# A change to a kernel

A Trainium2 kernel in raw Bass. Each change is traced through the code before it is run; then its result is given, and at the end why.

## The inputs

From the reference program:

~~~python
D_MODEL = 1024
BATCH = 1
SEQ = 1024
DEPTH = 2
N_HEADS = 8
HEAD_DIM = 64
ATT_WIDTH = N_HEADS * HEAD_DIM
POOL_GROUPS = 4
POOL_WIDTH = D_MODEL - ATT_WIDTH
POOL_GROUP_DIM = POOL_WIDTH // POOL_GROUPS
POOL_WINDOWS = (2, 4, 8, 16)
MIX_WIDTH = ATT_WIDTH + POOL_WIDTH
IN_WIDTH = 3 * ATT_WIDTH + POOL_WIDTH
DILATED_BRANCHES = ((128, 1), (512, 4), (2048, 16))
ROT_DIM = HEAD_DIM // 4
ROPE_THETA = 500000.0
N_EXPERT_GROUPS = 4
EXPERTS_PER_GROUP = 4
N_EXPERTS = N_EXPERT_GROUPS * EXPERTS_PER_GROUP
TOP_K_IN_GROUP = 2
D_EXPERT = D_MODEL // 4
RMS_EPS = 1e-6
NEG_INF = -1e30
kernel_name = "hybrid_dilated_attn_pool_hiermoe"
_drawn_inputs = setup_inputs
def setup_inputs(seed: int = 0) -> dict:
    key = jax.random.key(seed)
    ks = jax.random.split(key, 16)
    f32 = jnp.float32
    nrm = lambda k, shape: jax.random.normal(k, shape, dtype=f32)
    return {
        "x": nrm(ks[0], (BATCH, SEQ, D_MODEL)),
        "norm1_gain": 1.0 + 0.02 * nrm(ks[1], (DEPTH, D_MODEL)),
        "w_in": nrm(ks[2], (DEPTH, D_MODEL, IN_WIDTH)) * D_MODEL ** -0.5,
        "q_norm_gain": 1.0 + 0.02 * nrm(ks[3], (DEPTH, HEAD_DIM)),
        "k_norm_gain": 1.0 + 0.02 * nrm(ks[4], (DEPTH, HEAD_DIM)),
        "w_pool": nrm(ks[5], (DEPTH, POOL_GROUPS, POOL_GROUP_DIM, POOL_GROUP_DIM)) * POOL_GROUP_DIM ** -0.5,
        "pool_scale": 1.0 + 0.02 * nrm(ks[6], (DEPTH, POOL_WIDTH)),
        "w_out": nrm(ks[7], (DEPTH, MIX_WIDTH, D_MODEL)) * MIX_WIDTH ** -0.5,
        "norm2_gain": 1.0 + 0.02 * nrm(ks[8], (DEPTH, D_MODEL)),
        "w_group": nrm(ks[9], (DEPTH, D_MODEL, N_EXPERT_GROUPS)) * D_MODEL ** -0.5,
        "b_group": 0.01 * nrm(ks[10], (DEPTH, N_EXPERT_GROUPS)),
        "w_router": nrm(ks[11], (DEPTH, D_MODEL, N_EXPERTS)) * D_MODEL ** -0.5,
        "b_router": 0.01 * nrm(ks[12], (DEPTH, N_EXPERTS)),
        "w_gate": nrm(ks[13], (DEPTH, N_EXPERTS, D_MODEL, D_EXPERT)) * D_MODEL ** -0.5,
        "w_up": nrm(ks[14], (DEPTH, N_EXPERTS, D_MODEL, D_EXPERT)) * D_MODEL ** -0.5,
        "w_down": nrm(ks[15], (DEPTH, N_EXPERTS, D_EXPERT, D_MODEL)) * D_EXPERT ** -0.5,
    }
def setup_inputs(seed=0):
    import zlib
    import numpy as np
    out = dict(_drawn_inputs(seed))
    spreads = {}
    factors = {'q_norm_gain': 6.743, 'k_norm_gain': 8.0, 'b_group': 2.873, 'b_router': 4.261}
    for name, (base, spread) in spreads.items():
        noise = np.random.default_rng([zlib.crc32(name.encode()), seed]).standard_normal(out[name].shape)
        drawn = base * np.exp(spread * noise) if base else spread * noise
        out[name] = __import__('jax').numpy.asarray(drawn.astype(out[name].dtype))
    for name, factor in factors.items():
        out[name] = (out[name] * factor).astype(out[name].dtype)
    return out
~~~

## The kernel

This version passes the check below. Parts that the changes do not touch are left out, as marked.

~~~python
import math
from contextlib import ExitStack
import numpy as np
import concourse.bass as bass
from concourse import mybir
P = 128
DEPTH, SEQ, D = 2, 1024, 1024
HEADS, HD = 8, 64
ATT = HEADS * HD
NG, GD = 4, 128
POOL_WINDOWS = (2, 4, 8, 16)
BRANCHES = ((128, 1), (512, 4), (2048, 16))
ROT, THETA = HD // 4, 500000.0
EG, EPG = 4, 4
NE, FE = EG * EPG, 256
EPS = 1e-6
NEG = -1e30
T = SEQ // P
K = D // P
PAIRS = HEADS // 2
BLOCKS = (2 * SEQ - NE) // P + NE
ROWS = BLOCKS * P
# ... lines 23 to 26 left out
C_JJ = C_SIN + T * ROT
C_TOK = C_JJ + P
C_DESC = C_TOK + 2 * T
# ... lines 30 to 43 stand in the diff
    row = np.arange(P)[:, None]
    dist = (T - 1) * P + row - np.arange(SEQ)[None, :]
    count = np.zeros(dist.shape, np.int64)
# ... lines 47 to 53 left out
    ang = np.arange(SEQ, dtype=np.float32)[:, None] * inv_freq.astype(np.float32)[None, :]
    cos, sin = np.cos(ang).astype(np.float32), np.sin(ang).astype(np.float32)
    both = np.concatenate([cos, cos], 1), np.concatenate([-sin, sin], 1)
# ... lines 57 to 68 stand in the diff
    f16 = mybir.dt.float16
    f32, i32, bf16, f32r = mybir.dt.float32, mybir.dt.int32, mybir.dt.bfloat16, mybir.dt.float32r
    ALU, ACT, AX = mybir.AluOpType, mybir.ActivationFunctionType, mybir.AxisListType
    ds = bass.ds
    ctx = ExitStack()
    with ctx:
        def sb(name, shape, dt=f32):
            return ctx.enter_context(nc.sbuf_tensor(name, shape, dt))
        def sem(name):
# ... lines 78 to 84 stand in the diff
        AT_U = AT_V + T * ATT
        AT_K = AT_U + NG * (PAD + SEQ)
        AT_Q = AT_K + 4 * SEQ
        big_start = -(-nc.sbuf_base // 32) * 32
        big = sb("big", [P, AT_Q + 4 * SEQ])
# ... lines 90 to 98 left out
        A = sb("arena", [P, 8192])
        cst = sb("cst", [P, C_ALL])
        par_flat = sb("par_flat", [P, DEPTH * NPAR + K])
        par_all = par_flat[:, 0:DEPTH * NPAR].rearrange("p (l n) -> p l n", l=DEPTH)
        par = sb("par", [P, NPAR])
        wr_all = sb("wr_all", [P, DEPTH * K * NR + P])
# ... lines 105 to 113 stand in the diff
        qT = qT_r[:, :].rearrange("p (a s) -> p a s", a=PAIRS)
        kT = kT_r[:, :].rearrange("p (a s) -> p a s", a=PAIRS)
# ... lines 116 to 121 stand in the diff
        w_in_lo = [part(f"w_in_lo{i}", (2 * i + 1) * K * 512, K * 512) for i in range(2)]
        HALF_IN = K * 512 // 2
# ... lines 124 to 129 left out
        AT_E, E_GU, E_ALL = AT_V // 2, K * 2 * FE, K * 2 * FE + 2 * D
        assert AT_E + SLOTS * E_ALL <= AT_Q + 4 * SEQ
        w_gu = [big[:, AT_E + i * E_ALL:AT_E + i * E_ALL + E_GU].rearrange("p (k n) -> p k n", k=K)
# ... lines 133 to 139 stand in the diff
        xs = A[:, 0:D]
        sqz = A[:, 1024:1536].rearrange("p (h c) -> p h c", c=HD)
        rope = A[:, 1536:1792].rearrange("p (a h c) -> p a h c", a=2, h=HEADS)
# ... lines 143 to 152 left out
        prT = ring(3072, SEQ, inner=P)
        pr = ring(5120, SEQ)
        xs2 = ring(2048, D)
# ... lines 156 to 161 stand in the diff
        sg, act = A[:, 4096:4352], A[:, 4352:4608]
        aT = A[:, 4608:4864].rearrange("p (k n) -> p k n", n=P)
        y = ring(4864, D, RING)
# ... lines 165 to 168 left out
        x_ready = sem("x_ready")
        params = sem("params")
# ... lines 171 to 176 left out
        gain_in = sem("gain_in")
# ... lines 178 to 207 left out
        op_done = sem("op_done")
# ... lines 209 to 211 left out
        xt2_done = sem("xt2_done")
        h2T_ready = sem("h2T_ready")
        rt_done = sem("rt_done")
        logits = sem("logits")
        ge_ready = sem("ge_ready")
        ge_exp = sem("ge_exp")
        dm_ready = sem("dm_ready")
        dm_exp = sem("dm_exp")
        onehots = sem("onehots")
        ranks = sem("ranks")
        located = sem("located")
# ... lines 223 to 228 stand in the diff
        gu_done = sem("gu_done")
        silu_done = sem("silu_done")
        a_ready = sem("a_ready")
        a_t_done = sem("a_t_done")
        aT_ready = sem("aT_ready")
        dn_done = sem("dn_done")
        y0_ready = sem("y0_ready")
        y1_ready = sem("y1_ready")
        rows_t = sem("rows_t")
        rows_in = sem("rows_in")
# ... lines 239 to 256 stand in the diff
        class Chain:
            def __init__(self, eng, s):
                self.eng, self.s, self.n = eng, s, 0
            def link(self, ins):
                ins.then_inc(self.s, 1)
                self.n += 1
                self.eng.wait_ge(self.s, self.n)
            def restart(self):
                self.eng.sem_clear(self.s)
                self.n = 0
        def steps(eng, n, body, chain=None, ring=2, sure=0, maybe=None, begun=False):
            if not begun:
                body(0, 0, 0)
            loops = (n - 2) // ring
            for lo, hi in ((0, sure), (sure, loops)):
                if lo == hi:
                    continue
                if maybe and lo == sure:
                    body = maybe
                with eng.Fori(lo, hi) as j:
                    if chain:
                        chain.restart()
                    for i in range(1, ring + 1):
                        body(ring * j + i, i % ring, j + i // ring)
            if chain:
                chain.restart()
            for t in range(1 + ring * loops, n):
                body(t, t % ring, t // ring)
# ... lines 285 to 289 left out
        def first(t):
            return isinstance(t, int) and t == 0
        def last(t, n):
            return isinstance(t, int) and t == n - 1
        def spread(ap, n):
            return ap.unsqueeze(2).to_broadcast([ap.shape[0], ap.shape[1], n])
        places, at = {}, 6656
# ... lines 297 to 303 stand in the diff
        at = 0
        for name, n in (("tmp", 512), ("tmp2", 512), ("OH1", T * NE), ("OH2", T * NE), ("off", T * NE),
# ... lines 306 to 310 left out
        def R(name, inner=None):
            return places[name].rearrange("p (a b) -> p a b", b=inner) if inner else places[name]
# ... lines 313 to 315 left out
        def _(sp):
# ... lines 317 to 328 left out
            sp.wait_ge(s_ms, 2)
            with sp.Fori(0, DEPTH) as l:
                wout = w_out[ds(l, 1), :, :].rearrange("a (k p) n -> p (a k) n", p=P)
                sp.wait_ge(s_par, DEPTH * 4 * 16)
                used = sp.value_load(start_i[0:1, NE:NE + 1], min_val=2 * SEQ // P, max_val=BLOCKS)
                sp.wait_ge(dn_done, upto(l, BLOCKS, used - BLOCKS))
                load_in(l, 1, 2)
# ... lines 336 to 341 stand in the diff
                load_in(l, 3, 3)
                sp.wait_ge(z_done, upto(l, 4 * T, 4 * T - 1))
                for h in range(2):
                    sp.dma_start(w_o[h], wout[:, :, h * 512:(h + 1) * 512]).then_inc(s_wout[h], 16)
# ... lines 346 to 379 left out
        def _(pool):
# ... lines 381 to 390 left out
            for t in range(2, T):
                pool.dma_start(xr[:, t, :], x[0, t * P:(t + 1) * P, :]).then_inc(s_x[t], 16)
            for t in range(1, T):
                pool.wait_ge(s_x[t], 16)
                pool.sem_inc(x_ready, 1)
            pool.dma_start(cst[:, C_MASK:C_ID], consts[:, C_MASK:C_ID]).then_inc(s_mask, 16)
            pool.wait_ge(z_done, upto(0, 4 * T, 5))
            wr = wr_all[:, 0:DEPTH * K * NR].rearrange("p (l k n) -> p l k n", l=DEPTH, k=K)
            for l in range(DEPTH):
# ... lines 400 to 407 stand in the diff
                sA = W[:, 2, :, :].rearrange("p k n -> p (k n)")[:, 0:PAD + SEQ]
                sB = W[:, 2, :, :].rearrange("p k n -> p (k n)")[:, 1280:1280 + PAD + SEQ]
                pool.wait_ge(z_done, upto(l, 4 * T, 4 * T))
                pool.sem_inc(s_passed, 1)
# ... lines 412 to 414 left out
                def pool_group(g):
# ... lines 416 to 429 left out
                    ins = nc.gpsimd.tensor_tensor(out=u[:, PAD:], in0=src[:, PAD:], in1=u[:, PAD:],
# ... lines 431 to 449 left out
                pool.wait_ge(rows_known, upto(l, 1, 1))
                for i in range(2):
                    pool.wait_ge(s_tok[i], (l + 1) * (16 * (T // 2)) + 1)
                    pool.sem_inc(s_passed, 1)
                def load_rows(j, slot, m):
                    if not first(j):
# ... lines 456 to 490 stand in the diff
                                   (b_router, BIAS_R + EG, NE)):
# ... lines 492 to 494 left out
            def square_x(l, t, par_):
                a_.wait_ge(x_ready, upto(l, T, t + 1))
# ... lines 497 to 520 left out
            with a_.Fori(0, DEPTH) as l:
# ... lines 522 to 540 left out
                def in_act(t, par_, h):
# ... lines 542 to 547 left out
                    if h == 0 and last(t, T):
                        in_high(l, 2)
# ... lines 550 to 557 stand in the diff
                    if h and last(t, T):
                        a_.wait_ge(xt_done, upto(l, 2 * T, 2 * T))
# ... lines 560 to 581 left out
                with a_.Fori(0, PAIRS) as p:
# ... lines 583 to 613 left out
                    for h in range(2):
                        a_.wait_ge(at_done, upto(l, 2 * PAIRS, p * 2 + h + 1))
                        sc.activation(attT[:, p, h * 512:(h + 1) * 512], ps[:, 4 + h, :], ACT.Copy).then_inc(at_ev, 1)
                ch.restart()
# ... lines 618 to 623 stand in the diff
                    sc.activation(cat_hi[par_][:, 0:4, :], attT[:, :, ds(t * P, P)], ACT.Copy)
                    sc.activation(cat_hi[par_][:, 4:8, :], poolT[:, :, ds(t * P, P)], ACT.Copy).then_inc(cat_top, 1)
# ... lines 626 to 629 left out
                def out_act(t, par_, m):
# ... lines 631 to 636 left out
                    sc.activation(st[:, 2 + par_:3 + par_], st[:, par_:par_ + 1], ACT.Sqrt,
                                      bias=eps, scale=1.0 / D).then_inc(sd2, 1)
# ... lines 639 to 641 left out
                sc.activation(R("ee"), R("ge"), ACT.Exp).then_inc(ge_exp, 1)
                a_.wait_ge(dm_ready, upto(l, 1, 1))
                sc.activation(R("e2"), R("dm"), ACT.Exp).then_inc(dm_exp, 1)
# ... lines 645 to 655 stand in the diff
                    if not first(t):
                        moe_down(t - 1, *before(slot, m))
                    a_.wait_ge(a_t_done, upto(l, BLOCKS, t + 1))
                    sc.activation(aT, ps[:, 3, 0:FE].rearrange("p (k c) -> p k c", c=P), ACT.Copy).then_inc(aT_ready, 1)
                def maybe_down(t, slot, m):
                    with a_.If(used > t):
                        a_.wait_ge(silu_done, upto(l, BLOCKS, t + 1))
                        a_.wait_ge(aT_ready, upto(l, BLOCKS, t + 1))
# ... lines 664 to 670 stand in the diff
                    with a_.Else():
                        maybe_down(t - 1, *before(slot, m))
                        a_.sem_inc(silu_done, 1)
                        a_.sem_inc(aT_ready, 1)
                a_.wait_ge(routed, upto(l, 1, 1))
                a_.sem_inc(s_passed, 1)
# ... lines 677 to 686 left out
        def _(dve):
            ve = nc.vector
# ... lines 689 to 695 stand in the diff
            def rsqrt(ss, sd, r, tmp, scale):
                ch.link(ve.tensor_scalar(tmp, ss, scale, EPS, ALU.mult, ALU.add))
# ... lines 698 to 702 left out
            def times_gain(dst, gain, banks, waited):
                for h in range(2):
                    ins = ve.tensor_tensor(out=dst[:, 4 * h:4 * h + 4, :],
# ... lines 706 to 708 left out
            def norm_x(l, t, par_):
                dve.wait_ge(sd1, upto(l, T, t + 1))
                r = st[:, 4 + par_:5 + par_]
                rsqrt(st[:, par_:par_ + 1], st[:, 2 + par_:3 + par_], r, st[:, 6:7], 1.0 / D)
                ve.tensor_copy(st[:, ds(128 + t, 1)], r)
                ve.tensor_scalar(xs, xr[:, t, :], r, None, ALU.mult).then_inc(xs_ready, 1)
# ... lines 715 to 719 left out
            def gain1(l, n, par_):
                dve.wait_ge(xt_done, upto(l, 2 * T, n + 1))
                hi, lo = hT_hi[par_], hT_lo[par_]
                for h in range(2):
                    ins = ve.tensor_tensor(out=hi[:, 4 * h:4 * h + 4, :],
                                           in0=ps[:, h, :].rearrange("p (a c) -> p a c", c=P),
                                           in1=spread(par[:, G1 + 4 * h:G1 + 4 * h + 4], P), op=ALU.mult)
                ch.link(ins)
                for k in range(K):
                    ins = ve.scalar_tensor_tensor(out=lo[:, k, :], in0=ps[:, k // 4, (k % 4) * P:(k % 4 + 1) * P],
                                                  scalar=par[:, G1 + k:G1 + k + 1], in1=hi[:, k, :].bitcast(f32),
                                                  op0=ALU.mult, op1=ALU.subtract)
                ins.then_inc(hT_ready, 1)
            def in_low(l, i):
                raw = raw_in[i].rearrange("p k n -> p (k n)")
                for g in range(2):
                    c = slice(g * HALF_IN, (g + 1) * HALF_IN)
                    dve.wait_ge(win_top, upto(l, 8, 2 * i + g + 1))
                    ve.tensor_tensor(out=w_in_lo[i % 2][:, c], in0=raw[:, c],
                                     in1=w_in_hi[i % 2][:, c].bitcast(f32), op=ALU.subtract).then_inc(win_split, 1)
# ... lines 740 to 756 left out
            def norm_qk(l, t, par_, h):
                n = h * T + t
                dve.wait_ge(sqz_done, upto(l, 2 * T, n + 1))
                ch.link(ve.tensor_reduce(st[:, 16:24], sqz, AX.X, ALU.add))
                ch.link(ve.tensor_scalar(st[:, 16:24], st[:, 16:24], 1.0 / HD, EPS, ALU.mult, ALU.add))
                dve.sem_inc(var_ready, 1)
                dve.wait_ge(sdz, upto(l, 2 * T, n + 1))
                r, tmp, var = st[:, 48:56], st[:, 96:104], st[:, 16:24]
                scale = HD ** -0.5 if h == 0 else 1.0
                ch.link(ve.reciprocal(r, st[:, 32:40]))
                ch.link(ve.tensor_tensor(out=tmp, in0=var, in1=r, op=ALU.mult))
                ch.link(ve.tensor_tensor(out=tmp, in0=tmp, in1=r, op=ALU.mult))
                ch.link(ve.tensor_scalar(tmp, tmp, -0.5 * scale, 1.5 * scale, ALU.mult, ALU.add))
                ch.link(ve.tensor_tensor(out=r, in0=tmp, in1=r, op=ALU.mult))
                z = zn[par_]
                if not first(t):
                    dve.wait_ge(tqk_done, upto(l, 3 * T, t - 1 if h == 0 else T + 2 * t - 3))
                elif h == 1:
                    dve.wait_ge(tqk_done, upto(l, 3 * T, T - 1))
                ve.tensor_tensor(out=z, in0=ps[:, 2 + 2 * par_, :].rearrange("p (h c) -> p h c", c=HD),
                                 in1=spread(r, HD), op=ALU.mult).then_inc(zqk_free, 1)
                dve.wait_ge(zqk_free, upto(l, 2 * T, n + 1))
                g = par[:, GQK + HD * h:GQK + HD * (h + 1)].unsqueeze(1).to_broadcast([P, HEADS, HD])
                ch.link(ve.tensor_tensor(out=z, in0=z, in1=g, op=ALU.mult))
                half = ROT // 2
                def table(at, lo, n):
                    return cst[:, ds(at + lo + t * ROT, n)].unsqueeze(1).to_broadcast([P, HEADS, n])
                ve.tensor_tensor(out=rope[:, 0, :, :], in0=z[:, :, 0:ROT], in1=table(C_COS, 0, ROT), op=ALU.mult)
                ve.tensor_tensor(out=rope[:, 1, :, 0:half], in0=z[:, :, half:ROT], in1=table(C_SIN, 0, half), op=ALU.mult)
                ch.link(ve.tensor_tensor(out=rope[:, 1, :, half:ROT], in0=z[:, :, 0:half],
                                         in1=table(C_SIN, half, half), op=ALU.mult))
                ve.tensor_tensor(out=z[:, :, 0:ROT], in0=rope[:, 0, :, :], in1=rope[:, 1, :, :], op=ALU.add).then_inc(qk_ready, 1)
# ... lines 789 to 797 left out
            with dve.Fori(0, DEPTH) as l:
# ... lines 799 to 866 left out
                def add_bias(t, par_):
                    dve.wait_ge(rt_done, upto(l, T, t + 1))
                    ve.tensor_tensor(out=R("lg", NR)[:, ds(t, 1), :],
                                         in0=ps[:, 6 + par_, 0:NR].unsqueeze(1),
                                         in1=par[:, BIAS_R:BIAS_R + NR].unsqueeze(1), op=ALU.add).then_inc(logits, 1)
                def gain2(t, par_):
                    dve.wait_ge(xt2_done, upto(l, T, t + 1))
                    times_gain(h2T[par_], par[:, G2:G2 + K], 4, h2T_ready)
                def cat_low(t, par_):
                    dve.wait_ge(cat_top, upto(l, T, t + 1))
                    for c, src in ((0, attT), (4, poolT)):
# ... lines 878 to 884 stand in the diff
                        cat_low(t + 1, 1 - par_)
                    if not first(t):
                        gain2(t - 1, 1 - par_)
                    dve.wait_ge(op_done, upto(l, T, t + 1))
                    ve.tensor_tensor(out=xr[:, t, :], in0=ps[:, 2 * par_:2 * par_ + 2, :].rearrange("p a c -> p (a c)"),
                                         in1=xr[:, t, :], op=ALU.add).then_inc(x_upd, 1)
# ... lines 891 to 904 left out
                def tt(out_, a, b, op):
                    ch.link(ve.tensor_tensor(out=out_, in0=a, in1=b, op=op))
# ... lines 907 to 931 left out
                ve.tensor_tensor(out=R("M"), in0=R("OH1"), in1=R("OH2"), op=ALU.add).then_inc(onehots, 1)
# ... lines 933 to 947 left out
                big = R("tmp")[:, 0:NE * T].rearrange("p (e t) -> p e t", t=T)
                tt(big, spread(R("cnt"), T), cst[:, C_THR:C_THR + T].unsqueeze(1).to_broadcast([P, NE, T]), ALU.is_gt)
                ch.link(ve.tensor_reduce(R("te"), big, AX.X, ALU.add))
                big = R("tmp")[:, 0:NE * NE].rearrange("p (e f) -> p e f", f=NE)
# ... lines 952 to 955 left out
                ch.link(ve.scalar_tensor_tensor(out=base, in0=R("start").unsqueeze(1).to_broadcast([P, T, NE]),
                                                scalar=float(P), in1=off, op0=ALU.mult, op1=ALU.add))
                ch.link(ve.tensor_tensor(out=R("base"), in0=ps[:, 0, 0:T * NE], in1=R("base"), op=ALU.add))
                for k, OH in enumerate(("OH1", "OH2")):
# ... lines 960 to 966 stand in the diff
                ch.link(ve.tensor_reduce(R("blk"), R("tmp", 32), AX.X, ALU.add))
                ch.link(ve.tensor_scalar(R("blk"), R("blk"), -1.0, None, ALU.add))
                tt(R("tmp2", 32), spread(R("blk"), 32), count, ALU.is_equal)
                tt(in_block, R("tmp2", 32), spread(cst[:, C_TOK:C_TOK + 2 * T], 32), ALU.mult)
                ch.link(ve.scalar_tensor_tensor(out=R("posf"), in0=R("blk"), scalar=-float(P), in1=R("posf"),
                                                op0=ALU.mult, op1=ALU.add))
                for k in range(2):
                    ve.tensor_tensor(out=in_row[:, k * T:(k + 1) * T, :], in0=spread(R("posf")[:, k * T:(k + 1) * T], P),
# ... lines 975 to 981 stand in the diff
                big = R("tmp3").rearrange("p (j e) -> p j e", e=NE)
                tt(big, cst[:, C_JJ:C_JJ + 32].unsqueeze(2).to_broadcast([P, 32, NE]),
                   R("start").unsqueeze(1).to_broadcast([P, 32, NE]), ALU.is_ge)
                ch.link(ve.tensor_reduce(R("bef"), big, AX.X, ALU.add))
# ... lines 986 to 1006 stand in the diff
                    with dve.If(used > t):
                        y_evac(t, slot, m)
                        dve.wait_ge(a_ready, upto(l, BLOCKS, t + 1))
                        if not last(t, BLOCKS):
                            dve.wait_ge(xgT_ready, upto(l, BLOCKS, t + 2))
                        dve.wait_ge(y0_ready, upto(l, BLOCKS, t + 1))
                        dve.sem_inc(s_passed, 1)
                    with dve.Else():
                        dve.sem_inc(y0_ready, 1)
                def maybe_dve(t, slot, m):
                    with dve.If(used > t):
                        moe_dve(t, slot, m)
                    with dve.Else():
                        maybe_evac(t - 1, *before(slot, m))
                        if not last(t, BLOCKS):
                            dve.sem_inc(xgT_ready, 1)
                        dve.sem_inc(a_ready, 1)
# ... lines 1024 to 1056 stand in the diff
            te.transpose(ps[:, 7, 0:DEPTH * GQK], par_rows, ident[0:DEPTH * GQK, 0:DEPTH * GQK]).then_inc(rows_t, 1)
            def transposes(bank, srcs):
                for i, src in enumerate(srcs):
                    ins = te.transpose(ps[:, bank + i // 4, (i % 4) * P:(i % 4 + 1) * P], src, ident)
# ... lines 1061 to 1063 left out
            with pe.Fori(0, DEPTH) as l:
# ... lines 1065 to 1067 left out
                def z(par_, i, split):
                    hi = w_in_hi[i].rearrange("p (k n) -> p k n", k=K)
                    lo = w_in_lo[i].rearrange("p (k n) -> p k n", k=K)
                    for k in range(K):
                        if split is not None and k % (K // 2) == 0:
                            pe.wait_ge(win_split, upto(l, 8, 2 * split + k // (K // 2) + 1))
                        for n, (a, b) in enumerate(((hT_hi, hi), (hT_hi, lo), (hT_lo, hi))):
                            ins = te.matmul(ps[:, 2 + 2 * par_ + i, :], a[par_][:, k, :], b[:, k, :],
# ... lines 1076 to 1222 left out
                for k in range(2):
                    pe.wait_ge(located, upto(l, 2, k + 1))
                    for c in range(k * T, (k + 1) * T):
                        ins = te.matmul(ps[:, 2, 0:32], in_row[:, c, :], in_block[:, c, :],
# ... lines 1227 to 1239 left out
                def gate_up(t):
                    at = weights(t)
                    for k in range(K):
                        ins = te.matmul(ps[:, 2, :], xgT[:, k, :], big[:, ds(at + k * 2 * FE, 2 * FE)],
                                        start=k == 0, stop=k == K - 1)
                    ins.then_inc(gu_done, 1)
                def down(t):
                    pe.wait_ge(aT_ready, upto(l, BLOCKS, t + 1))
                    if not first(t):
                        pe.wait_ge(y0_ready, upto(l, BLOCKS, t))
                        pe.wait_ge(y1_ready, upto(l, BLOCKS, t))
                    pe.sem_inc(s_passed, 1)
                    at = weights(t)
                    for h in range(2):
                        for k in range(2):
                            ins = te.matmul(ps[:, 4 + h, :], aT[:, k, :], big[:, ds(at + (E_GU + k * D + 512 * h), 512)],
# ... lines 1256 to 1261 stand in the diff
                    if not first(t):
                        pe.wait_ge(a_ready, upto(l, BLOCKS, t))
                    pe.sem_inc(s_passed, 1)
# ... lines 1265 to 1293 left out
def kernel(**inputs):
    import concourse.bacc as bacc
    from concourse.bass_utils import run_bass_kernel_spmd
    nc = bacc.Bacc("TRN2", target_bir_lowering=False, num_devices=1)
    arrays = {n: np.ascontiguousarray(inputs[n]) for n in _INS}
# ... lines 1299 to 1305 stand in the diff
~~~

## The check

Each version is built for the chip and then run in the instruction-level simulator with its race detector on. The run must end, and the outputs must be finite and agree with the reference within bounds. A version can fail by a data race, a semaphore race, a deadlock, NaN or inf, wrong values, a read of memory that it has not written, or a refusal by the build. The simulator fills memory that was never written with NaN and refuses most reads of bytes that still belong to an earlier tile. The race detector takes semaphore waits and drains, with what follows from them, as order. Queue order serves between TensorE's matmuls and transposes, except in the row-tile case below; on another engine it does not order a compute instruction's write after an earlier compute instruction's read, whatever the distance. It also counts as data races, when nothing orders them, two engines on one PSUM bank and 32-partition quadrant, reads included; two matmuls from different row tiles of one tiling mode into one bank and quadrant; and two Pool instructions in which different Q7 cores both read or both write the same 16 partitions, the cores being counted from each operand's start partition. A wait on an engine's compute instruction covers its earlier compute instructions. Most reads of SBUF or PSUM bytes last written under another tensor's name are refused, padding included.

## Change 1, to the kernel above

~~~diff
--- before.py
+++ after.py
@@ -30,14 +30,16 @@
 C_THR = C_DESC + 4
 C_LT = C_THR + T
 C_INV = C_LT + NE * NE
-C_ALL = C_INV + 16
+C_SPARE = C_INV + 16
+C_ALL = C_SPARE + 32
 G1, G2, PSC = 0, K, 2 * K
 GQK = 2 * K + NG
 BIAS_R = GQK + 2 * HD
 NPAR = BIAS_R + NR
 RING = 3
-GATHS = 4
 SLOTS = 4
+AHEAD = 5
+OUT_ROWS = SEQ + ROWS
 BIAS = BLOCKS
 def shape_constants():
     c = np.zeros((P, C_ALL), np.float32)
@@ -57,12 +59,13 @@
     for at, table in zip((C_COS, C_SIN), both):
         c[:, at:at + T * ROT] = table.reshape(T, P, ROT).transpose(1, 0, 2).reshape(P, T * ROT)
     c[:, C_JJ:C_JJ + P] = np.arange(P)
-    c[:, C_TOK:C_TOK + 2 * T] = np.tile(P * np.arange(T), 2)[None, :] + row
+    c[:, C_TOK:C_TOK + 2 * T] = np.tile(P * np.arange(T), 2)[None, :] + row + 1
     c[:, C_DESC:C_DESC + 4] = 4 - np.arange(4)
     c[:, C_THR:C_THR + T] = np.where(np.arange(T) > 0, P * np.arange(T), -1)
     e = np.arange(NE)
     c[:, C_LT:C_LT + NE * NE] = (e[None, :] < e[:, None]).reshape(-1)
     c[:, C_INV:C_INV + 16] = 1.0 / (1.0 + np.arange(16))
+    c[:, C_SPARE:C_SPARE + 32] = SEQ + 1 + P * np.minimum(np.arange(32), BLOCKS - 1)[None, :] + row
     return c
 def trunk(nc, x, norm1_gain, w_in, q_norm_gain, k_norm_gain, w_pool, pool_scale, w_out,
           norm2_gain, w_group, b_group, w_router, b_router, w_gate, w_up, w_down, consts, out):
@@ -78,7 +81,6 @@
             return ctx.enter_context(nc.semaphore(name))
         ctx.enter_context(nc.allow_non_contiguous_dma(reason="small parameters, once"))
         token_rows = nc.dram_tensor("token_rows", (SEQ, D), f32, kind="Internal").ap()
-        y_table = nc.dram_tensor("y_table", (ROWS, D), f32, kind="Internal").ap()
         xr = sb("x_res", [P, T, D])
         PAD = 16
         AT_V = 4 * K * 512
@@ -105,9 +107,7 @@
         wpool = sb("wpool", [P, NG, GD])
         st = sb("st", [P, 160])
         gate_w = sb("gate_w", [P, 2, T])
-        pos_i = sb("pos_i", [P, 2, T], i32)
         row_tok = sb("row_tok", [P, 32], i32)
-        next_tok = sb("next_tok", [P, RING], i32)
         block_e = sb("block_e", [P, 32], i32)
         start_i = sb("start_i", [P, NE + 1], i32)
         ps = ctx.enter_context(nc.psum_tensor("ps", [P, 8, 512], f32))
@@ -116,6 +116,10 @@
         attT, poolT = qT, kT
         v = v_r[:, :].rearrange("p (t c) -> p t c", t=T)
         u_flat = big[:, AT_U:AT_U + K * 512]
+        gate_bits = xr[:, 0, 0:6 * T].bitcast(i32).rearrange("p (k c) -> p k c", k=3)
+        list_bits = xr[:, 0, 64:160].bitcast(i32).rearrange("p (k b) -> p k b", k=3)
+        list_gate = xr[:, 0, 160:192]
+        row_dst = xr[:, 0, 192:224].bitcast(i32)
         raw_in = [W[:, 1, :, :], W[:, 3, :, :], kT_r.rearrange("p (k n) -> p k n", k=K),
                   u_flat.rearrange("p (k n) -> p k n", k=K)]
         w_in_hi = [part(f"w_in_hi{i}", 2 * i * K * 512, K * 512) for i in range(2)]
@@ -133,7 +137,6 @@
                 for i in range(SLOTS)]
         w_dn = [big[:, AT_E + i * E_ALL + E_GU:AT_E + (i + 1) * E_ALL].rearrange("p (k n) -> p k n", k=2)
                 for i in range(SLOTS)]
-        gath = [big[:, AT_K + 2 * D * i:AT_K + 2 * D * (i + 1)].rearrange("p (k n) -> p k n", k=2) for i in range(GATHS)]
         def ring(at, size, n=2, inner=None):
             r = [A[:, at + size * i:at + size * (i + 1)] for i in range(n)]
             return [a.rearrange("p (k n) -> p k n", n=inner) for a in r] if inner else r
@@ -156,6 +159,7 @@
         h2T = ring(4096, D, inner=P)
         in_row = A[:, 4096:5120].bitcast(f16).rearrange("p (c r) -> p c r", r=P)
         in_block = A[:, 5120:5376].bitcast(f16).rearrange("p (c b) -> p c b", b=32)
+        in_gate = A[:, 5376:6144].bitcast(f16).rearrange("p (c k b) -> p c k b", k=3, b=32)
         junk2 = A[:, 6144:6656].bitcast(bf16)
         xg = ring(0, D, RING)
         xgT = A[:, 3072:4096].rearrange("p (k n) -> p k n", n=P)
@@ -223,6 +227,9 @@
         listed = sem("listed")
         rows_known = sem("rows_known")
         routed = sem("routed")
+        gate_parts = sem("gate_parts")
+        gates_listed = sem("gates_listed")
+        y_whole = sem("y_whole")
         w_loaded = sem("w_loaded")
         xtm_done = sem("xtm_done")
         xgT_ready = sem("xgT_ready")
@@ -239,18 +246,19 @@
         s_passed = sem("s_passed")
         def upto(l, per_layer, n):
             return l * per_layer + n + BIAS
+        def upto_added(l, n):
+            return l * (16 * BLOCKS) + 16 * n
         s_cst, s_x, s_par = sem("s_cst"), [sem(f"s_x{t}") for t in range(T)], sem("s_par")
         s_rows, s_wr = sem("s_rows"), sem("s_wr")
         s_mask = sem("s_mask")
         s_win = [[sem(f"s_win{c}{g}") for g in range(2)] for c in range(4)]
         s_wout = [sem(f"s_wout{c}") for c in range(2)]
-        s_wpool, s_fill = sem("s_wpool"), sem("s_fill")
+        s_wpool = sem("s_wpool")
         s_tok = [sem(f"s_tok{i}") for i in range(2)]
         s_w = [sem(f"s_w{i}") for i in range(SLOTS)]
         s_xg = [sem(f"s_xg{i}") for i in range(RING)]
-        s_y = [sem(f"s_y{i}") for i in range(RING)]
-        s_gath = [sem(f"s_gath{i}") for i in range(GATHS)]
-        s_out = sem("s_out")
+        s_base, s_add = sem("s_base"), sem("s_add")
+        s_again = [sem(f"s_again{t}") for t in range(T)]
         s_ms = sem("s_ms")
         s_dve, s_act, s_pool = sem("s_dve"), sem("s_act"), sem("s_pool")
         USES = [(BLOCKS + RING - 1 - i) // RING for i in range(RING)]
@@ -297,7 +305,8 @@
         for name, n in (("lg", T * NR), ("ge", T * EG), ("ee", T * EG), ("gm", T), ("gs", T), ("pt", T),
                         ("is1", T * 4), ("sm", T), ("goh", T * EG), ("es", T * EPG), ("m1", T), ("oh1", T * 4),
                         ("es2", T * EPG), ("m2", T), ("oh2", T * 4), ("dm", T), ("e2", T), ("rd", T),
-                        ("te", NE), ("start", NE), ("cnt", NE), ("posf", 2 * T), ("blk", 2 * T), ("bef", 32), ("M", T * NE)):
+                        ("te", NE), ("start", NE), ("cnt", NE), ("posf", 2 * T), ("blk", 2 * T), ("bef", 32), ("M", T * NE),
+                        ("parts", 6 * T), ("spare", 32)):
             places[name] = A[:, at:at + n]
             at += n
         assert at <= 8192
@@ -336,6 +345,13 @@
                 sp.wait_ge(pm_done, upto(l, 2 * NG, 0))
                 sp.dma_start(wpool[:, :, :], w_pool[ds(l, 1), :, :, :].rearrange("a g c e -> c (a g) e"))\
                     .then_inc(s_wpool, 16)
+                with sp.If(l > 0):
+                    sp.wait_ge(s_add, upto_added(l, 0))
+                    for t in range(T):
+                        sp.dma_start(xr[:, t, :], out[t * P:(t + 1) * P, :]).then_inc(s_again[t], 16)
+                    for t in range(T):
+                        sp.wait_ge(s_again[t], l * 16)
+                        sp.sem_inc(x_ready, 1)
                 sp.wait_ge(rows_t, 1)
                 sp.wait_ge(x_ready, upto(l, T, T))
                 load_in(l, 2, 1)
@@ -400,8 +416,6 @@
                 for src, at, n in ((w_group, 0, EG), (w_router, EG, NE)):
                     pool.dma_start(wr[:, l, :, at:at + n], src[l, :, :].rearrange("(k p) n -> p k n", p=P))\
                         .then_inc(s_wr, 16)
-            for j in range(2 * SEQ // P, BLOCKS):
-                pool.dma_start(y_table[j * P:(j + 1) * P, :], xr[:, 0, :]).then_inc(s_fill, 16)
             with pool.Fori(0, DEPTH) as l:
                 ch.restart()
                 pool.wait_ge(t_evac, upto(l, 3 * T, 3 * T))
@@ -456,35 +470,32 @@
                         pool.wait_ge(xtm_done, upto(l, BLOCKS, j - RING + 1))
                         pool.wait_ge(s_xg[slot], l * (16 * USES[slot]) + 16 * m)
                         pool.sem_inc(s_passed, 1)
-                    ch.link(nc.gpsimd.tensor_copy(next_tok[:, slot:slot + 1], row_tok[:, ds(j, 1)]))
                     pool.indirect_dma_start(
                         out=xg[slot], out_offset=None, in_=token_rows,
-                        in_offset=bass.IndirectOffsetOnAxis(ap=next_tok[:, slot:slot + 1], axis=0)).then_inc(s_xg[slot], 16)
-                ch.restart()
-                steps(pool, BLOCKS, load_rows, ch, ring=RING)
-                for i in range(RING):
-                    pool.wait_ge(s_y[i], (l + 1) * (16 * USES[i]) + 1)
+                        in_offset=bass.IndirectOffsetOnAxis(ap=row_tok[:, j:j + 1], axis=0)).then_inc(s_xg[slot], 16)
+                def add_rows(j):
+                    pool.wait_ge(y_whole, upto(l, BLOCKS, j + 1))
                     pool.sem_inc(s_passed, 1)
-                for t in range(T):
-                    if t >= GATHS:
-                        pool.wait_ge(x_ready, upto(l + 1, T, t - GATHS + 1))
+                    pool.indirect_dma_start(
+                        out=out, out_offset=bass.IndirectOffsetOnAxis(ap=row_dst[:, j:j + 1], axis=0),
+                        in_=y[j % RING], in_offset=None, compute_op=ALU.add).then_inc(s_add, 16)
+                for j in range(BLOCKS):
+                    load_rows(j, j % RING, j // RING)
+                    if j == 0:
+                        pool.wait_ge(s_base, (l + 1) * (16 * T))
                         pool.sem_inc(s_passed, 1)
-                    for k in range(2):
-                        pool.indirect_dma_start(
-                            out=gath[t % GATHS][:, k, :], out_offset=None,
-                            in_=y_table, in_offset=bass.IndirectOffsetOnAxis(ap=pos_i[:, k, t:t + 1], axis=0),
-                        ).then_inc(s_gath[t % GATHS], 16)
-            for t in range(T):
-                pool.wait_ge(x_ready, upto(DEPTH, T, t + 1))
-                pool.dma_start(out[0, t * P:(t + 1) * P, :], xr[:, t, :]).then_inc(s_out, 16)
-            pool.wait_ge(s_out, 16 * T)
+                    if j >= AHEAD:
+                        add_rows(j - AHEAD)
+                for j in range(BLOCKS - AHEAD, BLOCKS):
+                    add_rows(j)
+            pool.wait_ge(s_add, upto_added(DEPTH, 0))
         @block.scalar
         def _(a_):
             sc = nc.scalar
             for s in (params, q_high_in, k_high_in, win_top, gain_in, sd1, sqz_done, sdz, cat_top, v_copied, u_copied, t_evac, p_ready, pt0_ev, at_ev, sd2,
-                      ge_exp, dm_exp, silu_done, aT_ready, y1_ready):
+                      ge_exp, dm_exp, silu_done, aT_ready, y1_ready, y_whole):
                 a_.sem_inc(s, BIAS)
-            for s in s_y + s_tok:
+            for s in s_tok:
                 a_.sem_inc(s, 1)
             for l in range(DEPTH):
                 for src, at, n in ((q_norm_gain, GQK, HD), (k_norm_gain, GQK + HD, HD), (b_group, BIAS_R, EG),
@@ -550,8 +561,6 @@
                     a_.wait_ge(var_ready, upto(l, 2 * T, n + 1))
                     sc.activation(st[:, 32:40], st[:, 16:24], ACT.Sqrt).then_inc(sdz, 1)
                     if not first(t):
-                        if h == 0:
-                            a_.wait_ge(x_ready, upto(l, T, T))
                         evac_turned(h, t - 1, h)
                         if h:
                             evac_turned(h, t - 1, 2)
@@ -618,6 +627,7 @@
                 def store_tokens(t, par_):
                     a_.wait_ge(xs2_ready, upto(l, T, t + 1))
                     a_.dma_start(token_rows[ds(t * P, P), :], xs2[par_]).then_inc(s_tok[par_], 16)
+                    a_.dma_start(out[ds(t * P, P), :], xr[:, t, :]).then_inc(s_base, 16)
                 def cat_high(t, par_):
                     if not first(t):
                         a_.wait_ge(op_done, upto(l, T, t - 1))
@@ -645,11 +655,13 @@
                 in_high(l + 1, 0)
                 def moe_down(t, slot, m):
                     a_.wait_ge(dn_done, upto(l, BLOCKS, t + 1))
-                    a_.wait_ge(s_y[slot], l * (16 * USES[slot]) + 16 * m + 1)
+                    a_.wait_ge(y_whole, upto(l, BLOCKS, t + 2 - RING))
                     sc.activation(y[slot][:, 512:1024], ps[:, 5, :], ACT.Copy).then_inc(y1_ready, 1)
                     a_.wait_ge(y0_ready, upto(l, BLOCKS, t + 1))
                     a_.wait_ge(y1_ready, upto(l, BLOCKS, t + 1))
-                    a_.dma_start(y_table[ds(t * P, P), :], y[slot]).then_inc(s_y[slot], 16)
+                    if not first(t):
+                        a_.wait_ge(s_add, upto_added(l, t))
+                    a_.sem_inc(y_whole, 1)
                 def moe_act(t, slot, m):
                     a_.wait_ge(gu_done, upto(l, BLOCKS, t + 1))
                     sc.activation(sg, ps[:, 2, 0:FE], ACT.Silu).then_inc(silu_done, 1)
@@ -664,7 +676,7 @@
                         moe_down(t, slot, m)
                     with a_.Else():
                         a_.sem_inc(y1_ready, 1)
-                        a_.sem_inc(s_y[slot], 16)
+                        a_.sem_inc(y_whole, 1)
                 def maybe_act(t, slot, m):
                     with a_.If(used > t):
                         moe_act(t, slot, m)
@@ -689,7 +701,7 @@
             ch = Chain(dve, s_dve)
             for s in (staged, win_split, xs_ready, hT_ready, var_ready, zqk_free, qk_ready, sm_ready, pt1_ev, o_ev,
                       poolT_ready, cat_ready, x_upd, xs2_ready, h2T_ready, logits, ge_ready, dm_ready, onehots, located, rows_known, routed,
-                      xgT_ready, a_ready, y0_ready):
+                      xgT_ready, a_ready, y0_ready, gate_parts):
                 dve.sem_inc(s, BIAS)
             ch.link(ve.memset(wr_all[:, DEPTH * K * NR:], 0.0))
             dve.wait_ge(s_cst, 16)
@@ -878,7 +890,6 @@
                         ins = ve.tensor_tensor(out=cat_lo[par_][:, c:c + 4, :], in0=src[:, :, ds(t * P, P)],
                                                in1=cat_hi[par_][:, c:c + 4, :].bitcast(f32), op=ALU.subtract)
                     ins.then_inc(cat_ready, 1)
-                dve.wait_ge(s_fill, 16 * (BLOCKS - 2 * SEQ // P))
                 cat_low(0, 0)
                 def out_dve(t, par_, m):
                     if not last(t, T):
@@ -960,7 +971,6 @@
                     tt(R("tmp")[:, 0:T * NE], R(OH), R("base"), ALU.mult)
                     ch.link(ve.tensor_reduce(R("posf")[:, k * T:(k + 1) * T],
                                              R("tmp")[:, 0:T * NE].rearrange("p (t e) -> p t e", e=NE), AX.X, ALU.add))
-                ch.link(ve.tensor_copy(pos_i[:, :, :].rearrange("p k t -> p (k t)"), R("posf")))
                 count = cst[:, C_JJ:C_JJ + 32].unsqueeze(1).to_broadcast([P, 2 * T, 32])
                 ch.link(ve.tensor_scalar(R("blk"), R("posf"), 1.0 / P, None, ALU.mult))
                 tt(R("tmp", 32), spread(R("blk"), 32), count, ALU.is_ge)
@@ -975,7 +985,7 @@
                                      in1=cst[:, C_JJ:C_JJ + P].unsqueeze(1).to_broadcast([P, T, P]),
                                      op=ALU.is_equal).then_inc(located, 1)
                 dve.wait_ge(listed, upto(l, 1, 1))
-                ve.tensor_copy(row_tok[:, :], ps[:, 2, 0:32]).then_inc(rows_known, 1)
+                ve.tensor_scalar(row_tok[:, :], ps[:, 2, 0:32], -1.0, 0.0, ALU.add, ALU.max).then_inc(rows_known, 1)
                 ch.link(ve.tensor_copy(start_i[:, 0:NE], R("start")))
                 ch.link(ve.tensor_tensor(out=start_i[:, NE:NE + 1], in0=R("start")[:, NE - 1:NE],
                                          in1=R("te")[:, NE - 1:NE], op=ALU.add))
@@ -986,21 +996,45 @@
                 ve.tensor_scalar(block_e[:, :], R("bef"), -1.0, None, ALU.add).then_inc(routed, 1)
                 dve.wait_ge(routed, upto(l, 1, 1))
                 dve.sem_inc(s_passed, 1)
+                dve.wait_ge(s_base, (l + 1) * (16 * T))
+                dve.sem_inc(s_passed, 1)
+                bits = gate_w[:, :, :].rearrange("p k t -> p (k t)").bitcast(i32)
+                ve.tensor_scalar(gate_bits[:, 0, :], bits, 0x7FF, None, ALU.bitwise_and)
+                ve.tensor_scalar(gate_bits[:, 1, :], bits, 11, 0x7FF, ALU.logical_shift_right, ALU.bitwise_and)
+                ch.link(ve.tensor_scalar(gate_bits[:, 2, :], bits, 22, None, ALU.logical_shift_right))
+                ch.link(ve.tensor_copy(R("parts"), gate_bits[:, :, :].rearrange("p k c -> p (k c)")))
+                parts = R("parts").rearrange("p (k c) -> p k c", k=3)
+                tt(R("tmp3", 32), spread(R("blk"), 32), count, ALU.is_equal)
+                for k in range(3):
+                    ins = ve.tensor_tensor(out=in_gate[:, :, k, :], in0=R("tmp3", 32), in1=spread(parts[:, k, :], 32),
+                                           op=ALU.mult)
+                ins.then_inc(gate_parts, 1)
+                ch.link(ve.tensor_scalar(R("spare"), ps[:, 2, 0:32], 0.0, None, ALU.is_equal))
+                tt(R("spare"), R("spare"), cst[:, C_SPARE:C_SPARE + 32], ALU.mult)
+                ch.link(ve.scalar_tensor_tensor(out=row_dst[:, :], in0=ps[:, 2, 0:32], scalar=-1.0, in1=R("spare"),
+                                                op0=ALU.add, op1=ALU.add))
                 used = dve.value_load(start_i[0:1, NE:NE + 1], min_val=2 * SEQ // P, max_val=BLOCKS)
                 def rows_evac(t):
                     dve.wait_ge(xtm_done, upto(l, BLOCKS, t + 1))
                     times_gain(xgT, par[:, G2:G2 + K], 0, xgT_ready)
                 def y_evac(t, slot, m):
                     dve.wait_ge(dn_done, upto(l, BLOCKS, t + 1))
-                    dve.wait_ge(s_y[slot], l * (16 * USES[slot]) + 16 * m + 1)
+                    dve.wait_ge(y_whole, upto(l, BLOCKS, t + 2 - RING))
                     ve.tensor_copy(y[slot][:, 0:512], ps[:, 4, :]).then_inc(y0_ready, 1)
                 in_low(l + 1, 0)
                 rows_evac(0)
+                dve.wait_ge(gates_listed, upto(l, 1, 1))
+                ch.link(ve.tensor_copy(list_bits[:, :, :].rearrange("p k b -> p (k b)"), ps[:, 7, 0:96]))
+                ch.link(ve.scalar_tensor_tensor(out=list_bits[:, 1, :], in0=list_bits[:, 2, :], scalar=11,
+                                                in1=list_bits[:, 1, :], op0=ALU.logical_shift_left, op1=ALU.bitwise_or))
+                ch.link(ve.scalar_tensor_tensor(out=list_gate[:, :].bitcast(i32), in0=list_bits[:, 1, :], scalar=11,
+                                                in1=list_bits[:, 0, :], op0=ALU.logical_shift_left, op1=ALU.bitwise_or))
                 def moe_dve(t, slot, m):
                     if not last(t, BLOCKS):
                         rows_evac(t + 1)
                     dve.wait_ge(silu_done, upto(l, BLOCKS, t + 1))
-                    ve.tensor_tensor(out=act, in0=ps[:, 2, FE:2 * FE], in1=sg, op=ALU.mult).then_inc(a_ready, 1)
+                    ve.scalar_tensor_tensor(out=act, in0=ps[:, 2, FE:2 * FE], scalar=list_gate[:, ds(t, 1)], in1=sg,
+                                            op0=ALU.mult, op1=ALU.mult).then_inc(a_ready, 1)
                     if not first(t):
                         y_evac(t - 1, *before(slot, m))
                 def maybe_evac(t, slot, m):
@@ -1024,33 +1058,21 @@
                 steps(dve, BLOCKS, moe_dve, ring=RING, sure=SURE, maybe=maybe_dve)
                 maybe_evac(BLOCKS - 1, (BLOCKS - 1) % RING, (BLOCKS - 1) // RING)
                 ch.restart()
-                for t in range(T):
-                    b = t % GATHS
-                    dve.wait_ge(s_gath[b], l * (16 * 2 * (T // GATHS)) + 32 * (t // GATHS + 1))
-                    ch.link(ve.scalar_tensor_tensor(out=xr[:, t, :], in0=gath[b][:, 0, :], scalar=gate_w[:, 0, t:t + 1],
-                                                    in1=xr[:, t, :], op0=ALU.mult, op1=ALU.add))
-                    ve.scalar_tensor_tensor(out=xr[:, t, :], in0=gath[b][:, 1, :], scalar=gate_w[:, 1, t:t + 1],
-                                                in1=xr[:, t, :], op0=ALU.mult, op1=ALU.add).then_inc(x_ready, 1)
-                    if t in (0, 1, 3, 5):
-                        with dve.If(l < DEPTH - 1):
-                            if t == 0:
-                                norm_x(l + 1, 0, 0)
-                                dve.wait_ge(gain_in, upto(l + 1, 1, 1))
-                                gain1(l + 1, 0, 0)
-                                in_low(l + 1, 1)
-                            if t == 1:
-                                norm_x(l + 1, 1, 1)
-                            if t == 3:
-                                gain1(l + 1, 1, 1)
-                            if t == 5:
-                                dve.wait_ge(params, upto(l + 1, 1, 1))
-                                norm_qk(l + 1, 0, 0, 0)
-                        ch.restart()
+                with dve.If(l < DEPTH - 1):
+                    norm_x(l + 1, 0, 0)
+                    dve.wait_ge(gain_in, upto(l + 1, 1, 1))
+                    gain1(l + 1, 0, 0)
+                    in_low(l + 1, 1)
+                    norm_x(l + 1, 1, 1)
+                    gain1(l + 1, 1, 1)
+                    dve.wait_ge(params, upto(l + 1, 1, 1))
+                    norm_qk(l + 1, 0, 0, 0)
+                ch.restart()
         @block.tensor
         def _(pe):
             te = nc.tensor
             for s in (xt_done, z_done, tqk_done, s_done, pt0_done, pt1_done, pv_done, at_done, pm_done,
-                      op_done, xt2_done, rt_done, ranks, listed, xtm_done, gu_done, a_t_done, dn_done):
+                      op_done, xt2_done, rt_done, ranks, listed, gates_listed, xtm_done, gu_done, a_t_done, dn_done):
                 pe.sem_inc(s, BIAS)
             pe.wait_ge(s_cst, 16)
             pe.wait_ge(s_rows, 3 * 16)
@@ -1256,6 +1278,11 @@
                                             start=k == 0, stop=k == 1)
                     ins.then_inc(dn_done, 1)
                 xtm(0, 0, 0)
+                pe.wait_ge(gate_parts, upto(l, 1, 1))
+                for c in range(2 * T):
+                    ins = te.matmul(ps[:, 7, 0:96], in_row[:, c, :], in_gate[:, c, :, :].rearrange("p k b -> p (k b)"),
+                                    start=c == 0, stop=c == 2 * T - 1)
+                ins.then_inc(gates_listed, 1)
                 used = pe.value_load(start_i[0:1, NE:NE + 1], min_val=2 * SEQ // P, max_val=BLOCKS)
                 def moe_pe(t, slot, m):
                     pe.wait_ge(xgT_ready, upto(l, BLOCKS, t + 1))
@@ -1299,7 +1326,7 @@
     arrays["consts"] = shape_constants()
     args = [nc.dram_tensor(f"in_{n}", a.shape, mybir.dt.from_np(a.dtype), kind="ExternalInput").ap()
             for n, a in arrays.items()]
-    args.append(nc.dram_tensor("out_x", (1, SEQ, D), mybir.dt.float32, kind="ExternalOutput").ap())
+    args.append(nc.dram_tensor("out_x", (OUT_ROWS, D), mybir.dt.float32, kind="ExternalOutput").ap())
     trunk(nc, *args)
     r = run_bass_kernel_spmd(nc, [{f"in_{n}": a for n, a in arrays.items()}], core_ids=[0])
-    return r.results[0]["out_x"]
+    return r.results[0]["out_x"][:SEQ].reshape(1, SEQ, D)
~~~

### Trace

1. Hunks in order.
   - Constants: C_SPARE (32 columns), AHEAD=5 and OUT_ROWS are added, and C_TOK gains +1.
   - y_table, pos_i, next_tok and gath go away. Views gate_bits, list_bits, list_gate and row_dst are laid in xr[:,0,0:224]. in_gate is laid in A[5376:6144], and parts and spare join the small places.
   - Semaphores: gate_parts, gates_listed, y_whole, s_base, s_add and s_again replace s_fill, s_y, s_gath and s_out.
   - SP reloads xr from `out` when l > 0.
   - Pool loses the fill, gathers statically, and scatter-adds y into `out`.
   - ACT drops one x_ready wait, stores xr to `out`, and counts y_whole.
   - DVE splits the gate bits, lists gates and destinations, and folds the gate into act. The combine loop goes and the next layer's start is plain.
   - PE adds 16 matmuls into bank 7. The output is sliced to SEQ rows.

2. Sizes. BLOCKS = 2032//128+16 = 31, ROWS = 3968, OUT_ROWS = 4992. The small places from 6656 sum to 160 (lg) + 568 (the rest, through M) + 80 (new) = 808, so they end at 7464, under 8192. in_gate holds 16·3·32 = 1536 fp16 = 768 words, which fits exactly. The xr views occupy 0:48, 64:160, 160:192 and 192:224, which are disjoint. SBUF gains 128 bytes in cst and loses pos_i and next_tok. The growth is tiny and the total cannot be formed, because the widths of the first cst columns are left out.

3. Values of the row list. in_block now carries token+1 ≤ 1024, exact in fp16. A filled row gives token+1, so row_tok is the token. An empty row gives -1 clipped to 0. row_dst is `ps-1+spare`: for a filled row the token, and for an empty one SEQ+128j+row. Block 30's last row is 1024+3840+127 = 4991, inside OUT_ROWS. One block serves one expert, so its tokens are unique, and so are its spare rows. The duplicate-index warning of the Trainium skill's DMA page is met.

4. Gate bits. The three pieces have 11, 11 and 10 bits, each at most 2047, exact in fp16 and in fp32. One one-hot row selects one value, so the PSUM sum is exact. `(b2<<11)|b1`, then `<<11|b0`, rebuilds the word. The skill's scalar-operand page says bit-vector mode passes raw 32-bit lanes, and the converting copies are separate instructions. An empty row's gate is 0, so its y is 0.

5. Does writing xr[:,0] hurt the residual? DVE first waits `s_base, (l+1)*(16*T)`: 128 in layer 0, 256 in layer 1. That is the full count of eight stores, so every xr tile is already in `out`. DVE's own earlier reads for xs2 precede xs2_ready, which precedes the ACT store. The WAR is ordered through that semaphore.

6. PSUM. DVE reads bank 2 for spare and row_dst before rows_evac(0) increments xgT_ready, and gate_up(0) needs that. The bank 7 matmuls follow gate_parts, and DVE reads after gates_listed. The printed MoE users are banks 0, 1 (rows), 2, 3, 4 and 5, so nothing printed meets bank 7 there. Router reads of bank 7 lie behind the routing result.

7. Arena. Gathers into 0:3072 may start at rows_known, while DVE goes on to use tmp3. The older `bef` computation uses tmp3 after the same increment; its address is left out. The new small places lie above 6656. xgT is written by DVE after linked waits that cover the in_gate reads. sg and act overwrite in_row, and y overwrites in_gate, only after gu_done or dn_done, which come from PE after the gate matmuls.

8. The y ring. For t=0 the wait is BIAS-1, met. For t=3, slot 0: y_whole ≥ BIAS+2 means block 1 is whole, and ACT waited `s_add ≥ 16` before that increment, so add 0 has read y[0]. For t=30: block 28 is whole, 16·28 is reached, so adds 0..27 are finished and slot 0 is free. DVE uses the same wait. y_whole follows y0_ready and y1_ready, so Pool sees both halves.

9. Can two adds hit one token together? y_whole for used block t requires adds 0..t-1 complete, and add t waits for it. All used blocks therefore serialise at the full count. From t=used on, the Else branch increments without s_add, so add t may overlap add t-1. Its rows are all spare rows at SEQ+128t, distinct bytes. No intermediate s_add value is waited on there: SP and Pool wait for 496 and 992 in total. A detector treating an indirect write as the whole of `out` would object; by actual addresses nothing overlaps.

10. Deadlock with AHEAD=5. ACT at t waits add t-1, issued in Pool iteration j=t+4 after load_rows(t+4), which needs xtm_done through block t+1. ACT reaches moe_down(t) inside moe_act(t+1), after gu_done of t+1, which already implies xtm of t+1. At the tail, t=30 waits add 29, issued in the trailing loop after y_whole for block 29. No cycle appears.

11. Layer turn. SP at l=1 waits s_add ≥ 496, loads eight tiles, and waits each s_again at 16 before x_ready. Layer 0 produced 8 counts, so the thresholds continue. All row_dst and list_gate reads lie before that total. ACT squares after x_ready and DVE norm_x after sd1, so arena writes also follow the last y read. load_in(l,1,2), needed by in_low(l+1,1), is issued earlier on SP. The removed ACT x_ready wait guarded gath, which no longer exists. Expert weight reads precede the transposes in PE order.

12. Base store of layer 1: it overwrites rows that SP read before x_ready, and Pool waits s_base = 256 before its first add. Ordered.

13. Who writes `out` rows 1024..4991 before the adds read them? Nobody, and the fill of y_table is gone. An accumulate reads its destination, so spare rows may start as NaN. Only `[:SEQ]` returns, and no gather or SP load touches spare rows, so a NaN cannot spread. Whether the output tensor starts initialised, or such a read is refused, is not printed and the Trainium skill does not say. This stays the main risk.

14. Operand rules: an accumulating DMA from Pool is allowed. scalar_tensor_tensor takes one PSUM input and one SBUF input. row_tok and row_dst slices are [P,1].

15. Weighing: no ordering or arithmetic fault was found. The riskiest new access is the scatter-add into `out`, closed for tokens by `a_.wait_ge(s_add, upto_added(l, t))` and for padding by unique spare rows outside the returned slice. The forecast is a pass, with doubt from the unwritten spare rows.

Verdict before the run: it passes the check (chance of passing: 66 in 100).

### Result

The version passed the check.

## Why change 1 passed

A near version failed with a data race:

~~~text
RaceCondition: Single-core race (core 0)
WRITE(next_dst) without proper synchronization with prior op READ(next_dst) that updates s_add to 352, but this WRITE only waited on s_add >= 336.
Prior Instruction I-775 :  PL DMACopy out=[dt.float32@out_x_set:[[1024, 4992], [1, 1024]]] in=[dt.float32@arena_set+4864:[[8192, 128], [1, 1024]], dt.int32@next_dst_set:[[3, 128], [1, 1]], R[Pool_last_index_773]] queue=qPoolDynamic mode=Copy oob_is_err=True cce_op=AluOpType.add single_packet=False ant_dge_precooked=False  update:S[s_add]+=16
[cut]
~~~

From that version to this one (the hunks that bear on the fault; 2 others are left out):

~~~diff
--- before.py
+++ after.py
@@ -109,6 +109,4 @@
         gate_w = sb("gate_w", [P, 2, T])
         row_tok = sb("row_tok", [P, 32], i32)
-        next_tok = sb("next_tok", [P, RING], i32)
-        next_dst = sb("next_dst", [P, RING], i32)
         block_e = sb("block_e", [P, 32], i32)
         start_i = sb("start_i", [P, NE + 1], i32)
@@ -472,36 +471,22 @@
                         pool.wait_ge(s_xg[slot], l * (16 * USES[slot]) + 16 * m)
                         pool.sem_inc(s_passed, 1)
-                    ch.link(nc.gpsimd.tensor_copy(next_tok[:, slot:slot + 1], row_tok[:, ds(j, 1)]))
                     pool.indirect_dma_start(
                         out=xg[slot], out_offset=None, in_=token_rows,
-                        in_offset=bass.IndirectOffsetOnAxis(ap=next_tok[:, slot:slot + 1], axis=0)).then_inc(s_xg[slot], 16)
-                def add_rows(j, slot):
+                        in_offset=bass.IndirectOffsetOnAxis(ap=row_tok[:, j:j + 1], axis=0)).then_inc(s_xg[slot], 16)
+                def add_rows(j):
                     pool.wait_ge(y_whole, upto(l, BLOCKS, j + 1))
                     pool.sem_inc(s_passed, 1)
-                    ch.link(nc.gpsimd.tensor_copy(next_dst[:, slot:slot + 1], row_dst[:, ds(j, 1)]))
                     pool.indirect_dma_start(
-                        out=out, out_offset=bass.IndirectOffsetOnAxis(ap=next_dst[:, slot:slot + 1], axis=0),
-                        in_=y[slot], in_offset=None, compute_op=ALU.add).then_inc(s_add, 16)
-                def move_rows(j, slot, m):
-                    load_rows(j, slot, m)
-                    if not isinstance(j, int) or j >= AHEAD:
-                        add_rows(j - AHEAD, (slot - AHEAD) % RING)
-                ch.restart()
-                for j in range(AHEAD + 1):
-                    move_rows(j, j % RING, j // RING)
+                        out=out, out_offset=bass.IndirectOffsetOnAxis(ap=row_dst[:, j:j + 1], axis=0),
+                        in_=y[j % RING], in_offset=None, compute_op=ALU.add).then_inc(s_add, 16)
+                for j in range(BLOCKS):
+                    load_rows(j, j % RING, j // RING)
                     if j == 0:
                         pool.wait_ge(s_base, (l + 1) * (16 * T))
                         pool.sem_inc(s_passed, 1)
-                n_loops = (BLOCKS - AHEAD - 1) // RING
-                with pool.Fori(0, n_loops) as i:
-                    ch.restart()
-                    for k in range(RING):
-                        j = AHEAD + 1 + k
-                        move_rows(RING * i + j, j % RING, i + j // RING)
-                ch.restart()
-                for j in range(AHEAD + 1 + RING * n_loops, BLOCKS):
-                    move_rows(j, j % RING, j // RING)
+                    if j >= AHEAD:
+                        add_rows(j - AHEAD)
                 for j in range(BLOCKS - AHEAD, BLOCKS):
-                    add_rows(j, j % RING)
+                    add_rows(j)
             pool.wait_ge(s_add, upto_added(DEPTH, 0))
         @block.scalar
~~~

The place most likely to break is the offset list that each scatter-add reads while it runs. ACT's `a_.wait_ge(s_add, upto_added(l, t))` stands only in `moe_down`. For an unused block, `maybe_down` does `a_.sem_inc(y1_ready, 1)` and `a_.sem_inc(y_whole, 1)` with no wait on s_add, so Pool may go on while earlier adds are in flight.

The near version copied offsets into a ring of three, `next_dst[:, slot:slot + 1]`. The message gives s_add 352 = 16·22, which is add 21 of layer 0, against a wait of 336 = 16·21. The overwriting copy is likely the one for add 24, the next in slot 0. Block 21 was then likely the last used one, and nothing made Pool wait for add 21.

Here `row_dst[:, j:j + 1]` is read directly. Each block has its own column, written once per layer. The columns lie in `xr[:, 0, 192:224]`; SP reloads that tile in layer 1 only after `sp.wait_ge(s_add, upto_added(l, 0))`, that is 496, the full count of 31 adds. The deciding rule is the message's: a compute write must be ordered after the completion of the DMA that reads the same bytes. The DMA page likewise makes the full semaphore count the sign of completion.

The trace in hindsight. The forecast was right. Step 9 saw that unused blocks skip the s_add wait, and step 11's "All row_dst and list_gate reads lie before that total" closes it.

Step 4's "so its y is 0" is false for unused blocks: nothing computes y there, and the add sends an earlier block's values, which only spare rows receive. Step 7's "linked waits that cover the in_gate reads" is false: PE reads in_gate, and xgT (3072:4096) does not overlap it (5376:6144).

Step 7 also rested on the left-out address of tmp3. Step 13's doubt is settled for the check only: the adds onto unwritten spare rows were accepted. The chip was not run.

To carry over. When a DMA reads its offsets from a small reused ring, check that every branch, the skipped-block one included, waits for the DMA that last read the slot; one column per block needs only the wait before the whole list is rewritten.
